# A change to a kernel

A Trainium2 kernel in Tile. Each change is traced through the code before it is run; then its result is given, and at the end why.

## The inputs

From the reference program:

~~~python
D_MODEL = 1024
BATCH = 1
SEQ = 256
DEPTH = 2
GRID_W = 64
CTX_LEN = 256
WIN_H = 8
WIN_W = 16
HD_A = 64
H_A = D_MODEL // 2 // HD_A
H_B = 4
DV_B = D_MODEL // 2 // H_B
DK_B = DV_B // 2
MLSTM_CHUNK = 64
HD_C = 128
H_C = D_MODEL // HD_C
KV_C = max(H_C // 4, 1)
Q_BLOCK = 128
ROPE_THETA = 10000.0
N_EXPERTS = 16
N_GROUPS = 4
EXP_PER_GROUP = N_EXPERTS // N_GROUPS
TOP_K = 2
D_FF_EXPERT = D_MODEL // 2
N_EVEN = (DEPTH + 1) // 2
N_ODD = DEPTH // 2
D_MIX = H_A * HD_A + H_B * DV_B
SIZES_EVEN = (H_A * HD_A, H_A * HD_A, H_A * HD_A,
              H_B * DK_B, H_B * DK_B, H_B * DV_B, H_B * DV_B, 4 * H_B)
D_IN_EVEN = sum(SIZES_EVEN)
SIZES_ODD = (H_C * HD_C, KV_C * HD_C, KV_C * HD_C)
D_IN_ODD = sum(SIZES_ODD)
EPS = 1e-6
NEG_BIG = -1e30
kernel_name = "hybrid_natten_mlstm_gqa_moe_prefix"
_drawn_inputs = setup_inputs
def setup_inputs(seed: int = 0) -> dict:
    key = jax.random.key(seed)
    ks = jax.random.split(key, 32)
    D = D_MODEL
    def nrm(k, shape, scale):
        return jax.random.normal(k, shape, jnp.float32) * scale
    i_b = nrm(ks[13], (N_EVEN, 2, H_B), 0.1)
    f_b = 3.0 + 3.0 * jax.random.uniform(ks[14], (N_EVEN, 2, H_B), jnp.float32)
    mlstm_gate_b = jnp.stack([i_b[:, 0], f_b[:, 0], i_b[:, 1], f_b[:, 1]], axis=1).reshape(N_EVEN, 4 * H_B)
    return {
        "x": nrm(ks[0], (BATCH, SEQ, D), 1.0),
        "c": nrm(ks[1], (BATCH, D), 1.0),
        "ctx": nrm(ks[2], (BATCH, CTX_LEN, D), 1.0),
        "c_ctx": nrm(ks[3], (D,), 1.0),
        "ada_w": nrm(ks[4], (DEPTH, D, 6 * D), 0.5 * D ** -0.5),
        "ada_b": nrm(ks[5], (DEPTH, 6 * D), 0.02),
        "norm_mix_g": 1.0 + nrm(ks[6], (DEPTH, D), 0.05),
        "norm_ffn_g": 1.0 + nrm(ks[7], (DEPTH, D), 0.05),
        "even_w_in": nrm(ks[8], (N_EVEN, D, D_IN_EVEN), D ** -0.5),
        "even_w_out": nrm(ks[9], (N_EVEN, D_MIX, D), D_MIX ** -0.5),
        "na_q_norm_g": 1.0 + nrm(ks[10], (N_EVEN, HD_A), 0.05),
        "na_k_norm_g": 1.0 + nrm(ks[11], (N_EVEN, HD_A), 0.05),
        "na_rpb": nrm(ks[12], (N_EVEN, H_A, 2 * WIN_H - 1, 2 * WIN_W - 1), 0.02),
        "mlstm_gate_b": mlstm_gate_b,
        "mlstm_norm_g": 1.0 + nrm(ks[15], (N_EVEN, H_B * DV_B), 0.05),
        "odd_w_in": nrm(ks[16], (N_ODD, D, D_IN_ODD), D ** -0.5),
        "odd_w_out": nrm(ks[17], (N_ODD, H_C * HD_C, D), (H_C * HD_C) ** -0.5),
        "gqa_q_norm_g": 1.0 + nrm(ks[18], (N_ODD, HD_C), 0.05),
        "gqa_k_norm_g": 1.0 + nrm(ks[19], (N_ODD, HD_C), 0.05),
        "router_w": nrm(ks[20], (D, N_EXPERTS), D ** -0.5),
        "router_b": nrm(ks[21], (N_EXPERTS,), 0.01),
        "exp_w1": nrm(ks[22], (DEPTH, N_EXPERTS, D, D_FF_EXPERT), D ** -0.5),
        "exp_w3": nrm(ks[23], (DEPTH, N_EXPERTS, D, D_FF_EXPERT), D ** -0.5),
        "exp_w2": nrm(ks[24], (DEPTH, N_EXPERTS, D_FF_EXPERT, D), D_FF_EXPERT ** -0.5),
    }
def setup_inputs(seed=0):
    import zlib
    import numpy as np
    out = dict(_drawn_inputs(seed))
    spreads = {}
    factors = {'na_q_norm_g': 8.0,
     'na_k_norm_g': 8.0,
     'na_rpb': 31.159,
     'mlstm_norm_g': 3.077,
     'gqa_q_norm_g': 8.0,
     'gqa_k_norm_g': 8.0}
    for name, (base, spread) in spreads.items():
        noise = np.random.default_rng([zlib.crc32(name.encode()), seed]).standard_normal(out[name].shape)
        drawn = base * np.exp(spread * noise) if base else spread * noise
        out[name] = __import__('jax').numpy.asarray(drawn.astype(out[name].dtype))
    for name, factor in factors.items():
        out[name] = (out[name] * factor).astype(out[name].dtype)
    return out
~~~

## The kernel

This version passes the check below. Parts that the changes do not touch are left out, as marked.

~~~python
import math
from contextlib import ExitStack
import concourse.bass as bass
import concourse.tile as tile
from concourse import mybir
F32 = mybir.dt.float32
F32R = mybir.dt.float32r
I32 = mybir.dt.int32
AF = mybir.ActivationFunctionType
OP = mybir.AluOpType
AX = mybir.AxisListType
PSUM = bass.MemoryType.PSUM
DRAM = bass.MemoryType.DRAM
P = 128
D = 1024
J = D // P
L = 256
S = 256
T = L + S
NB = T // P
H_A, HD_A = 8, 64
H_B, DK_B, DV_B = 4, 64, 128
H_C, HD_C, KV_C = 8, 128, 2
NE = 16
F = 512
EPS = 1e-6
NEG = -1e30
CAP, HALF = 128, 64
FAR = -3000.0
SMALL = (("c", (J, 2)), ("ada_b", (2, 6, J)), ("norm_mix", (2, J)), ("norm_ffn", (2, J)), ("na_q", (1,)), ("na_k", (1,)),
         ("mng", (H_B,)), ("gate_b", (1,)), ("rw", (J, 32)), ("rb", (NE,)), ("gqa", (2,)))
SMALLS = sum(math.prod(d) for _, d in SMALL)
CLR = 2
TA = 4
EARLY = [6,0,0,0,5,0,0,0]
BGA = [2]*4
BGM = [[0,1,0,1]]*4
RING3 = 4
DIRECT = 2
LOOPAT=1
LOOK1=4
A1T='a'
A1A=[2,2,2,2,1,0]
A1B=[0]*4
A1C=[2,1]*4
BGP=0
BGQ=0
# ... lines 48 to 54 stand in the diff
PBUF=3
YSB=2
ACB=1
AH1=0
# ... lines 59 to 65 stand in the diff
YT=11
# ... lines 67 to 73 stand in the diff
    with ctx:
        _model(tc, nc, ctx, A, out, dbg or {})
def _model(tc, nc, ctx, A, out, dbg):
    V, SC, PE, GP, SY = nc.vector, nc.scalar, nc.tensor, nc.gpsimd, nc.sync
    const = ctx.enter_context(tc.tile_pool(name="const", bufs=1, reuse_waits="tile"))
    ring = ctx.enter_context(tc.tile_pool(name="ring", bufs=RING1, reuse_waits="tile"))
    psum = ctx.enter_context(tc.tile_pool(name="psum", bufs=1, space=PSUM))
    dram = ctx.enter_context(tc.tile_pool(name="dram", bufs=1, space=DRAM))
    PB = {"a": 2, "t": 2, "o": 2, "pj": 1, "ad": 1}
    def pt_(shape, tag, dt=F32):
        return psum.tile(shape, dt, tag=tag, name=tag, bufs=PB[tag])
    def wt_(shape, tag, dt=F32):
        pool = cur["late"] if tag in cur.get("lt", ()) else cur["wk"]
        return pool.tile(shape, dt, tag=tag, name=tag, bufs=cur["wb"].get(tag, 1))
    cur = {}
    def dump(name, ap):
        if name in dbg:
            SY.dma_start(dbg[name], ap)
    rings = [ring] * RING1
    pinned = []
    def pin(d):
        if pinned and pinned[0] is nc.cur_bb:
            tc.add_manual_dep(d.ins, pinned[1], mybir.DependencyInfo(mybir.DependencyClass.NoSync, mybir.DependencyReason.DATA), reason="order")
        pinned[:] = [nc.cur_bb, d.ins.name]
    def slot_pool():
        rings.append(rings.pop(0))
        return rings[-1]
    def wslot():
        pool = slot_pool()
        return pool.tile([P, 2048], F32, tag="w", name="w")
    def wtile(src, a, c, pool=None, t=None):
        if t is None:
            t = (pool or slot_pool()).tile([P, 2048], F32, tag="w", name="w")
        t = t.rearrange("p (a c) -> p a c", a=a)
        pin(SY.dma_start(t, src))
        return t
    xst = ExitStack()
    xp = xst.enter_context(tc.tile_pool(name="xp", bufs=1, side="right", reuse_waits="tile"))
    XT = xp.tile([P, J, T], F32, name="XT")
    smt = const.tile([P, SMALLS], F32, name="smt")
    SY.dma_start(smt, A["smalls"])
    xsrc = A["xT"].rearrange("(j p) t -> p j t", p=P)
    SY.dma_start(XT, xsrc)
    small, at_ = {}, 0
    for name, dims in SMALL:
        n = math.prod(dims)
        t = smt[:, at_:at_ + n]
        if len(dims) > 1:
            ax = "abc"[:len(dims)]
            t = t.rearrange(f"p ({' '.join(ax)}) -> p {' '.join(ax)}", **dict(zip(ax, dims)))
        small[name] = t
        at_ += n
    jp = const.tile([P, P], F32, name="jp")
    GP.iota(jp, pattern=[[1, P]], base=0, channel_multiplier=-1, allow_small_or_imprecise_dtypes=True)
    slots = const.tile([P, P], F32, name="slots")
    GP.iota(slots, pattern=[[1, P]], base=0, channel_multiplier=0, allow_small_or_imprecise_dtypes=True)
    pidx = const.tile([P, 1], F32, name="pidx")
    GP.iota(pidx, pattern=[[0, 1]], base=0, channel_multiplier=1, allow_small_or_imprecise_dtypes=True)
    ident = const.tile([P, P], F32, name="ident")
    V.tensor_scalar(ident, jp, 0.0, None, op0=OP.is_equal)
    ones = const.tile([P, P], F32, name="ones")
    V.memset(ones, 1.0)
    pcol = const.tile([P, NB], F32, name="pcol")
    for b in range(NB):
        V.tensor_scalar(pcol[:, b:b + 1], pidx, float(b * P - 2 * T), None, op0=OP.add)
    home = const.tile([P, 1], F32, name="home")
    V.tensor_scalar(home, pidx, float(2 * T), None, op0=OP.add)
    sl = const.tile([P, J, 32], F32, name="sl")
    V.memset(sl, 0.0)
    SC.activation(sl[:, :, 0:2], small["c"], AF.Silu)
    tri = const.tile([P, P], F32, name="tri")
    V.tensor_scalar(tri, jp, 0.0, None, op0=OP.is_gt)
    maskf = const.tile([P, P], F32, name="maskf")
    V.tensor_scalar(maskf, jp, 0.0, NEG, op0=OP.is_lt, op1=OP.mult)
# ... lines 148 to 154 left out
    def rsqrt(dst, src, mul, shape):
# ... lines 156 to 159 left out
        for _ in range(3):
# ... lines 161 to 166 left out
    def turned(quads, n, tag="t"):
        qs = wt_([P, T], "y")[:, 0:n]
        V.tensor_copy(qs, quads)
# ... lines 170 to 173 left out
    def token_rstd():
        quads = pt_([P, T], "a")
        for j in range(J):
            square_sum(quads, j, "y")
        return rstd_of(quads)
    def square_sum(quads, j, tag, held=None):
        sq = wt_([P, T], tag)
        SC.activation(sq, XT[:, j, :], AF.Square)
        todo = {j: sq}
        if held is not None:
            held[j] = sq
            todo = dict(held) if len(held) == 4 else {}
        side_by_side((quads, i % 4, ones[:, 0:32], q, i < 4, i >= 4) for i, q in todo.items())
        if todo and held:
            held.clear()
# ... lines 189 to 194 left out
    def rstd_of(quads):
        n, nb = T, NB
        tp = turned(quads, n)
# ... lines 198 to 227 left out
    def splitw(w, eng=V):
        a, b = w.shape[1:] if len(w.shape) == 3 else (1, w.shape[1])
        both = []
        for tag in ("hi", "lo"):
            t = wt_([P, 1024], tag, F32R)[:, 0:a * b]
            both.append(t.rearrange("p (a b) -> p a b", a=a) if len(w.shape) == 3 else t)
        hi, lo = both
        SC.copy(hi, w)
        eng.tensor_tensor(lo, w, hi.bitcast(F32), op=OP.subtract)
        return hi, lo
# ... lines 238 to 374 left out
        V.tensor_copy(ctl[:, NX:NX + 1], inc[0:1, NE - 1:NE])
        return ext, inc
    def block_list(pool, ext, inc, cap, step, y):
        lst, num = y[:, NX * NE:(NE + 3) * NX].rearrange("p (t x) -> p t x", t=3), pool.tile([1, NX], I32, name="num")
        le = y[:, 0:NX * NE].rearrange("p (x e) -> p x e", e=NE)
        sq_ = [P, NX, NE]
        V.tensor_tensor(le, inc[:, None, :].to_broadcast(sq_), slots[:, 0:NX, None].to_broadcast(sq_), op=OP.is_le)
        V.tensor_reduce(lst[:, 0, :], le, axis=AX.X, op=OP.add)
        V.tensor_tensor(le, le, ext[:, None, :].to_broadcast(sq_), op=OP.mult)
        V.tensor_reduce(lst[:, 1, :], le, axis=AX.X, op=OP.add)
        V.tensor_tensor(lst[:, 2, :], slots[:, 0:NX], lst[:, 1, :], op=OP.subtract)
        V.tensor_tensor(le, slots[:, None, 0:NE].to_broadcast(sq_), lst[:, 0, :, None].to_broadcast(sq_), op=OP.is_equal)
        V.tensor_tensor(le, le, cap[:, None, :].to_broadcast(sq_), op=OP.mult)
        V.tensor_reduce(lst[:, 1, :], le, axis=AX.X, op=OP.add)
        V.scalar_tensor_tensor(lst[:, 2, :], lst[:, 2, :], float(step), lst[:, 1, :], op0=OP.mult, op1=OP.add)
        V.tensor_scalar(lst[:, 0, :], lst[:, 0, :], float(NE - 1), None, op0=OP.min)
        V.tensor_copy(num, lst[0:1, 0, :])
        return lst, num
    def experts(l):
        return (A["exp_w1"][l].rearrange("e (p j) f -> e p j f", p=P),
                A["exp_w3"][l].rearrange("e (p j) f -> e p j f", p=P),
                A["exp_w2"][l].rearrange("e (p j) d -> e p j d", p=P))
    below = const.tile([P, 4, 4], F32, name="below")
    V.tensor_tensor(below, slots[:, None, 0:4].to_broadcast([P, 4, 4]), slots[:, 0:4, None].to_broadcast([P, 4, 4]), op=OP.is_lt)
    V.tensor_scalar(below, below, -1.2e-38, None, op0=OP.mult)
    BIG = 6
    BLOCKS = [(0,), (1,), (8, 9), (2,), (3,), (10, 11), (4,), (5,), (12, 13), (6,), (7,), (14, 15)]
    class Stream:
        def __init__(self):
            self.w, self.ctl, self.reg, self.loaded = experts(0), None, {}, {}
            up = lambda i: [(l, x, q) for x in range(2) for q in range(2) for l in BLOCKS[i]]
            down = lambda i: [(l, 2, q) for q in range(2) for l in BLOCKS[i]]
            self.todo = [k for i in range(FIX) for k in up(i)] + [k for i in range(FIX) for k in down(i)]
            for i in range(FIX, len(BLOCKS) + 1):
                self.todo += (up(i) if i < len(BLOCKS) else []) + (down(i - 1) if i > FIX else [])
        def load(self):
            l, x, q = self.todo.pop(0)
            w = self.w[x]
            if l < FIX:
                src = w[l]
            else:
                if l not in self.reg:
                    c = NX + 1 + l
                    self.reg[l] = nc.values_load(self.ctl[0:1, c:c + 1], engines=[mybir.EngineType.SP], min_val=0, max_val=NE - 1)
                src = w[bass.ds(self.reg[l], 1)].rearrange("o p j f -> p (o j) f")
            m = 4 if x < 2 else 2
            self.loaded[l, x, q] = wtile(src[:, m * q:m * q + m, :], m, 2048 // m)
        def take(self, *key):
            while key not in self.loaded:
                self.load()
            return self.loaded[key]
    def moe_rows(finish, shift, rows, yacc, fst, st, rt, ahead1, stream):
        yr = None
        n, nb = T, NB
        w1, w3, w2 = experts(0)
        halves = {}
        def put_row(b, i, tp, r, shift):
            if i == 0:
                halves[b] = wt_([P, D], "xg")
            half = halves_of(halves[b], i)
            if i:
                V.scalar_tensor_tensor(half, tp, r, shift, op0=OP.mult, op1=OP.add)
                SY.dma_start(rows[b * P:(b + 1) * P, :], halves[b])
            else:
                SC.activation(half, tp, AF.Copy, scale=r)
                GP.tensor_tensor(half, half, shift, op=OP.add)
        cn = pt_([P, NE], "pj")
        def counts(msk):
            for b in range(nb):
                PE.matmul(cn, lhsT=ones, rhs=msk[:, b, :], start=(b == 0), stop=(b == nb - 1))
        pos, wts, turn_ = finish(rt, put_row, *shift, counts)
        bg(99)
        fst.close()
        cur["late"] = st.enter_context(tc.tile_pool(name="late0", bufs=1, side="right", reuse_waits="tile"))
# ... lines 449 to 456 stand in the diff
            m = pos.shape[-1]
            SC.copy(aux[:, :, :, 1], wts)
            V.tensor_tensor(aux[:, :, :, 2], wts, aux[:, :, :, 1].bitcast(F32), op=OP.subtract)
            V.tensor_tensor(aux[:, :, :, 0], pcol[:, :, None].to_broadcast([P, nb, m]), pos, op=OP.subtract)
        put_aux(aux[:, :, 0:FIX], pos[:, :, 0:FIX], wts[:, :, 0:FIX])
        V.tensor_scalar(aux[:, :, 0:FIX, 3], turn_[:, :, 0:FIX], float(T), None, op0=OP.mult)
        IDX, IDX2, WE, XG, XH, XL, H13, AC, AH, AL, BACK, Y = ({} for _ in range(12))
        is_small = lambda i: len(BLOCKS[i]) == 2
        def parts():
            for i in range(len(BLOCKS) + 1):
                if i < len(BLOCKS):
                    if is_small(i):
                        yield None
                    else:
                        for x in range(2):
                            for q in range(4):
                                w = stream.take(BLOCKS[i][0], x, q // 2)
                                yield splitw(w[:, 2 * (q % 2):2 * (q % 2) + 2, :], GP if i == 0 and x == 0 and q < PRE else V)
                if i:
                    if is_small(i - 1):
                        yield None
                    else:
                        for q in range(4):
                            yield splitw(stream.take(BLOCKS[i - 1][0], 2, q // 2)[:, q % 2, :])
        ahead, source = [], parts()
        def part():
            while len(ahead) <= LOOK and None not in ahead:
                ahead.append(next(source, None))
            return ahead.pop(0)
        def one_hot(i):
            ls = BLOCKS[i]
            m = len(ls)
            src = (pos if i < FIX else lpos)[:, :, ls[0]:ls[0] + m, None]
            oh = wt_([P, nb, P], "oh", F32R)
            V.tensor_tensor(oh.rearrange("p b (l r) -> p b l r", l=m), slots[:, None, None, 0:P // m].to_broadcast([P, nb, m, P // m]),
                            src.to_broadcast([P, nb, m, P // m]), op=OP.is_equal)
            return oh
        def slot_rows(oh, auxcol, idx, we, m=1):
            tb = pt_([P, 4 * m], "ad")
            for b in range(nb):
                PE.matmul(tb, lhsT=oh[:, b], rhs=auxcol(b), start=(b == 0), stop=(b == nb - 1))
            for i in range(m):
                s = slice(P // m * i, P // m * (i + 1))
                V.tensor_scalar(idx[s], tb[s, 4 * i:4 * i + 1], home[s], None, op0=OP.add)
                V.tensor_reduce(we[s], tb[s, 4 * i + 1:4 * i + 3], axis=AX.X, op=OP.add)
            return tb
        def way_back(ohs, back):
            bp = pt_([P, T], "pj")
            for b in range(nb):
                PE.transpose(bp[:, b * P:(b + 1) * P], ohs[:, b].bitcast(F32), ident)
            SC.copy(back, bp)
        def gather(idx):
            xg = wt_([P, D], "xg")
            GP.indirect_dma_start(out=xg, out_offset=None, in_=rows[:, :],
                                  in_offset=bass.IndirectOffsetOnAxis(ap=idx[:, :1], axis=0), bounds_check=T - 1, oob_is_err=False)
            return xg
        def scatter(ys, idx):
            GP.indirect_dma_start(out=yacc[:, :], out_offset=bass.IndirectOffsetOnAxis(ap=idx[:, :1], axis=0),
                                  in_=ys, in_offset=None, bounds_check=2 * T - 1, oob_is_err=False)
        def table(i):
            l, m = BLOCKS[i][0], len(BLOCKS[i])
            IDX[i], WE[i] = wt_([P, 1], "idx", I32), wt_([P, 1], "we")
            oh = one_hot(i)
            tb = slot_rows(oh, lambda b: aux[:, b, l:l + m, :], IDX[i], WE[i], m)
            if i not in DIR:
                IDX2[i] = wt_([P, 1], "idx2", I32)
                for k in range(m):
                    s = slice(P // m * k, P // m * (k + 1))
                    V.tensor_tensor(IDX2[i][s], tb[s, 4 * k + 3:4 * k + 4], IDX[i][s], op=OP.add)
            if i:
                XG[i] = gather(IDX[i])
            return oh
        def x_split(i, h, xt):
            s = slice(4 * h, 4 * h + 4)
# ... lines 531 to 561 left out
        def up(i):
            H13[i] = []
            for x in range(2):
                h_ = pt_([P, F], "o")
                H13[i].append(h_)
                if is_small(i):
                    if x == 0:
                        assert part() is None
                    for q in range(2):
                        ws = [stream.take(l, x, q) for l in BLOCKS[i]]
                        for k in range(4):
                            two_halves(h_, XH[i][:, 4 * q + k, :], [w[:, k, :] for w in ws], q + k == 0, 4 * q + k == J - 1)
                    continue
                for kk in range(4):
                    hi, lo = part()
                    for k in (2 * kk, 2 * kk + 1):
                        PE.matmul(h_, lhsT=XH[i][:, k, :], rhs=hi[:, k % 2, :], start=(k == 0), stop=False)
                        PE.matmul(h_, lhsT=XH[i][:, k, :], rhs=lo[:, k % 2, :], start=False, stop=False)
                        PE.matmul(h_, lhsT=XL[i][:, k, :], rhs=hi[:, k % 2, :], start=False, stop=(k == J - 1))
        def silu_product(ac, h1, h3):
            chunks = lambda t: t.rearrange("p (q k) -> p k q", k=4)
            a = ac.rearrange("p (k q) -> p k q", k=4)
            SC.activation(a, chunks(h1), AF.Silu)
            V.tensor_tensor(a, a, chunks(h3), op=OP.mult)
        def gated(i):
            AC[i] = wt_([P, F], "ac")
            silu_product(AC[i], *H13[i])
        def a_turn(i):
            at = pt_([P, 4, P], "pj")
            for k in range(4):
                PE.transpose(at[:, k, :], AC[i][:, k * P:(k + 1) * P], ident)
            if is_small(i):
                AH[i] = wt_([P, 4, P], "ah")
                SC.copy(AH[i], at)
                return
            AH[i], AL[i] = wt_([P, 4, P], "ah", F32R), wt_([P, 4, P], "al", F32R)
            SC.copy(AH[i], at)
            V.tensor_tensor(AL[i], at, AH[i].bitcast(F32), op=OP.subtract)
        DIR = range(len(BLOCKS) - DIRECT, len(BLOCKS))
        def down_(i):
            yp = [pt_([P, 512], "t") for _ in range(2)]
            if is_small(i):
                assert part() is None
            for k in range(4):
                if is_small(i):
                    ws = [stream.take(l, 2, k // 2)[:, k % 2, :] for l in BLOCKS[i]]
                else:
                    hi, lo = part()
                for c in range(2):
                    s = slice(c * 512, (c + 1) * 512)
                    if is_small(i):
                        two_halves(yp[c], AH[i][:, k, :], [w[:, s] for w in ws], k == 0, k == 3)
                        continue
                    PE.matmul(yp[c], lhsT=AH[i][:, k, :], rhs=hi[:, s], start=(k == 0), stop=False)
                    PE.matmul(yp[c], lhsT=AH[i][:, k, :], rhs=lo[:, s], start=False, stop=False)
                    PE.matmul(yp[c], lhsT=AL[i][:, k, :], rhs=hi[:, s], start=False, stop=(k == 3))
                yield
            if i in DIR:
                Y[i] = wt_([P, D], "ys" if i < DIR[-1] else "xh", F32R), wt_([P, D], "xg", F32R)
                for c in range(2):
                    yh, yl = (y[:, c * 512:(c + 1) * 512] for y in Y[i])
                    SC.activation(yh, yp[c], AF.Copy, scale=WE[i])
                    V.scalar_tensor_tensor(yl, yp[c], WE[i], yh.bitcast(F32), op0=OP.mult, op1=OP.subtract)
            else:
                ys = wt_([P, D], "ys")
                for c in range(2):
                    SC.activation(ys[:, c * 512:(c + 1) * 512], yp[c], AF.Copy, scale=WE[i])
                scatter(ys, IDX2[i])
            yield
        def residual0(j, ps):
            for m in range(2):
                s = slice(m * L, (m + 1) * L)
                V.scalar_tensor_tensor(XT[:, j, s], ps[:, s], mod[0][:, 5, j, m:m + 1], XT[:, j, s], op0=OP.mult, op1=OP.add)
        oh0 = table(0)
        nx = NX
        ctl = rt.tile([1, nx + 1 + NE], I32, name="ctl")
        stream.ctl = ctl
        space = rt.tile([P, (DYN + 3) * DYN], F32, name="space")
        rank, perm = ranked(cn, wt_([P, F], "ac"), space, ((FIX, 0, DYN),), ctl)
        cap = rt.tile([P, NE], F32, name="cap")
        V.memset(cap, float(CAP))
# ... lines 643 to 648 stand in the diff
        todo = nc.values_load(ctl[0:1, nx:nx + 1], min_val=0, max_val=nx)
        est = ExitStack()
        fb = est.enter_context(tc.tile_pool(name="fb0", bufs=1, reuse_waits="tile"))
        with tc.For_i(0, todo, 1) as it:
            lst, num = block_list(fb, ext, inc, cap, CAP, wt_([P, T], "y"))
            e = nc.values_load(num[0:1, bass.ds(it, 1)], min_val=0, max_val=NE - 1)
            off = fb.tile([P, 1], F32, name="off")
            V.tensor_copy(off, lst[:, 2, bass.ds(it, 1)])
            px = fb.tile([P, nb], F32, name="px")
            V.tensor_copy(px, pos[:, :, bass.ds(e, 1)].rearrange("p b o -> p (b o)"))
            V.tensor_scalar(px, px, off, None, op0=OP.subtract)
            wx = fb.tile([P, nb], F32, name="wx0")
            V.tensor_copy(wx, wts[:, :, bass.ds(e, 1)].rearrange("p b o -> p (b o)"))
            axx = fb.tile([P, nb, 1, 4], F32R, name="axx")
            V.memset(axx.bitcast(F32), 0.0)
            put_aux(axx, px[:, :, None], wx[:, :, None])
            idx, we = fb.tile([P, 1], I32, name="idxf"), fb.tile([P, 1], F32, name="wef")
            ohs = wt_([P, nb, P], "oh", F32R)
            V.tensor_tensor(ohs, slots[:, None, :].to_broadcast([P, nb, P]), px[:, :, None].to_broadcast([P, nb, P]), op=OP.is_equal)
            slot_rows(ohs, lambda b: axx[:, b, 0, :], idx, we)
            xg = gather(idx)
            back = wt_([P, T], "y")
            way_back(ohs, back)
            xs = wt_([P, D], "xg").rearrange("p (j r) -> p j r", j=J)
            for i in range(2):
                xt = pt_([P, 4, P], "a")
                for j in range(4):
                    PE.transpose(xt[:, j, :], xg[:, (4 * i + j) * P:(4 * i + j + 1) * P], ident)
                V.tensor_copy(xs[:, 4 * i:4 * i + 4], xt)
            hh = []
            for wsrc in (w1, w3):
                src = wsrc[bass.ds(e, 1)].rearrange("o p j f -> p (o j) f")
                h_ = pt_([P, F], "o")
                hh.append(h_)
                for kk in range(4):
                    w = wt_([P, 1024], "ys").rearrange("p (a b) -> p a b", a=2)
                    SY.dma_start(w, src[:, 2 * kk:2 * kk + 2, :])
                    for i in range(2):
                        k = 2 * kk + i
                        PE.matmul(h_, lhsT=xs[:, k, :], rhs=w[:, i, :], start=(k == 0), stop=(k == J - 1))
            ac = wt_([P, F], "ac")
            silu_product(ac, *hh)
            at = pt_([P, 4, P], "pj")
            for k in range(4):
                PE.transpose(at[:, k, :], ac[:, k * P:(k + 1) * P], ident)
            as_ = wt_([P, 4, P], "ah")
            V.tensor_copy(as_, at)
            src = w2[bass.ds(e, 1)].rearrange("o p j d -> p (o j) d")
            yp = [pt_([P, 512], "t") for _ in range(2)]
            for k in range(4):
                w = wt_([P, D], "ys")
                SY.dma_start(w, src[:, k, :])
                for c in range(2):
                    PE.matmul(yp[c], lhsT=as_[:, k, :], rhs=w[:, c * 512:(c + 1) * 512],
                              start=(k == 0), stop=(k == 3))
            ys = wt_([P, D], "ys")
            SC.activation(ys[:, 0:512], yp[0], AF.Copy, scale=we)
            V.tensor_scalar(ys[:, 512:], yp[1], we, None, op0=OP.mult)
            for j in range(J):
                o = pt_([P, T], "a")
                PE.matmul(o, lhsT=ys[:, j * P:(j + 1) * P], rhs=back, start=True, stop=True)
                residual0(j, o)
        est.close()
        table(1)
        y = wt_([P, T], "y")
        code = y[:, 2 * DYN * DYN:][:, 0:nb * NE].rearrange("p (b e) -> p b e", b=nb)
        V.scalar_tensor_tensor(code, turn_, 1024.0, pos, op0=OP.mult, op1=OP.add)
        for dst, src in ((lpos, code), (lwts, wts)):
            for b in range(0, nb, 2):
                t = y[:, 0:2 * DYN * DYN].rearrange("p (b r e) -> p b r e", b=2, r=DYN)
                for i in range(2):
                    V.tensor_tensor(t[:, i], perm, src[:, b + i, None, FIX:].to_broadcast([P, DYN, DYN]), op=OP.mult)
                V.tensor_reduce(dst[:, b:b + 2, FIX:], t, axis=AX.X, op=OP.add)
        with tc.issue_after(turned0.ins):
            lp, second = lpos[:, :, FIX:], aux[:, :, FIX:, 3]
            V.tensor_scalar(second, lp, 1024.0, float(T), op0=OP.is_ge, op1=OP.mult)
            V.scalar_tensor_tensor(lp, second.bitcast(F32), -1024.0 / T, lp, op0=OP.mult, op1=OP.add)
            put_aux(aux[:, :, FIX:], lp, lwts[:, :, FIX:])
            second = aux[:, :, FIX + BIG:, 0].rearrange("p b (i l) -> p b i l", l=2)[:, :, :, 1]
            V.tensor_scalar(second, second.bitcast(F32), float(-HALF), None, op0=OP.add)
            for _ in range(PRE, LOOK + 1):
                ahead.append(next(source))
            for i in range(2, LEAD):
                table(i)
        n_ = len(BLOCKS)
        for i in range(n_ + 1):
            if i < n_:
                up(i)
            if i + 1 < n_:
                x_turn(i + 1)
            if i == n_ - 1:
                backs = wt_([P, 2, T], "xg", F32R)
                for d in DIR:
                    BACK[d] = backs[:, DIR[-1] - d, :]
                    way_back(one_hot(d), BACK[d])
            if i == n_:
                while stream.todo:
                    stream.load()
                ahead1(AH1)
                yr = [wslot().rearrange("p (a c) -> p a c", a=2) for _ in range(4)]
                for b in (0, 2, 1, 3):
                    pin(SY.dma_start(yr[b], yacc[b * 2 * P:(b + 1) * 2 * P, :].rearrange("(a p) c -> p a c", p=P)))
                ahead1(6)
            dn = down_(i - 1) if i else iter(())
            next(dn, None)
            if i < n_:
                gated(i)
            next(dn, None)
            next(dn, None)
            if i < n_:
                a_turn(i)
            next(dn, None)
            next(dn, None)
            if i + LEAD < n_:
                table(i + LEAD)
        for b in range(2):
            for a in range(2):
                V.tensor_tensor(yr[b][:, a], yr[b][:, a], yr[2 + b][:, a], op=OP.add)
        acc = {}
        def put_back(j, es, first, last):
            for e in es:
                for y in Y[e]:
                    PE.matmul(acc[j], lhsT=y[:, j * P:(j + 1) * P], rhs=BACK[e], start=first, stop=last and y is Y[e][1],
                              skip_group_check=True)
                    first = False
        def sums(j):
            for b in range(nb):
                PE.matmul(acc[j][:, b * P:(b + 1) * P], lhsT=yr[b // 2][:, b % 2, j * P:(j + 1) * P], rhs=ident,
                          start=False, stop=b == nb - 1, skip_group_check=True)
        quads, held = pt_([P, T], "ad"), {}
        tags = ("a", "a", "o", "o", "pj", "t", "t", "a")
        for j0, j1 in ((0, 6), (6, 8)):
            for j in range(j0, j1):
                acc[j] = pt_([P, T], tags[j])
                put_back(j, DIR[:-1], True, False)
            for j in range(j0, j1):
                put_back(j, DIR[-1:], False, False)
            for j in range(j0, j1):
                sums(j)
                residual0(j, acc[j])
                square_sum(quads, j, "hi", held)
        return quads
    def moe_chip(finish, shift, fst, rt, rowp):
        n, nb = S, S // P
        w1, w3, w2 = experts(1)
        r_hi = rowp.tile([P, nb, D], F32R, name="r_hi")
        r_lo = rowp.tile([P, nb, D], F32R, name="r_lo")
        def put_row(b, i, tp, r, shift):
            t = wt_([P, F], "ac").rearrange("p (k q) -> p k q", k=J)
            hi, lo = halves_of(r_hi[:, b], i), halves_of(r_lo[:, b], i)
            V.scalar_tensor_tensor(t, tp, r, shift, op0=OP.mult, op1=OP.add)
            SC.copy(hi, t)
            GP.tensor_tensor(lo, t, hi.bitcast(F32), op=OP.subtract)
        cn = pt_([P, NE], "ad")
        def counts(msk):
            for b in range(nb):
                PE.matmul(cn, lhsT=ones, rhs=msk[:, b, :], start=(b == 0), stop=(b == nb - 1))
        pos, wts, _ = finish(rt, put_row, *shift, counts)
        fst.close()
        fb = fst.enter_context(tc.tile_pool(name="fb1", bufs=1, reuse_waits="tile"))
        if RING4:
            ring4 = fst.enter_context(tc.tile_pool(name="ring4", bufs=RING4, reuse_waits="tile"))
            rings.extend([ring4] * RING4)
        acc = [pt_([P, 2, S], t) for t in ("a", "a", "t", "t")]
        for t in acc:
            PE.matmul(t, lhsT=zero, rhs=zero[:, None, :].to_broadcast([P, 4, P]), start=True, stop=False, skip_group_check=True)
        QUART = HALF // 2
        MED = 5
        LAST = FIX + 1 + MED
        SMALL0 = LAST + 1
        LANES = SMALL0 + DYN - 1 - MED
        GROUPS = [(0, 1), (9, 10), (2, 3), (11, 12), (4, 5), (13, 14), (6, 7), (15, 16), (LAST,)]
        OH, X = {}, {}
        def pick(src, *parts):
            total = sum(len(ps) * width for ps, width in parts)
            ohs = wt_([P, nb, 4 * HALF], "oh", F32R)[:, :, 0:total]
            x = wt_([P, J, 4 * HALF], "x")[:, :, 0:total]
            at_ = 0
            for ps, width in parts:
                m = len(ps)
                oh = ohs[:, :, at_:at_ + m * width].rearrange("p b (l r) -> p b l r", r=width)
                V.tensor_tensor(oh, slots[:, None, None, 0:width].to_broadcast([P, nb, m, width]),
                                src[:, :, ps[0]:ps[-1] + 1, None].to_broadcast([P, nb, m, width]), op=OP.is_equal)
                for i, p in enumerate(ps):
                    OH[p], X[p] = (oh, i), x[:, :, at_ + i * width:at_ + (i + 1) * width]
                at_ += m * width
            yield from picked(ohs, x, total)
        def picked(oh, x, cols):
            nj = 1 << (512 // cols).bit_length() - 1
            for q in range(J // nj):
                xt = pt_([P, nj, cols], "pj")
                for jj in range(nj):
                    j = nj * q + jj
                    for b in range(nb):
                        for r in (r_hi, r_lo):
                            PE.matmul(xt[:, jj], lhsT=r[:, b, j * P:(j + 1) * P], rhs=oh[:, b],
                                      start=(b == 0 and r is r_hi), stop=(b == nb - 1 and r is r_lo))
                SC.copy(x[:, nj * q:nj * q + nj], xt)
                yield
        def up(hs, xs, load):
            for half in range(2):
                ws = [load(), load()]
                for h, x in zip(hs, xs):
                    for i in range(4):
                        k = 4 * half + i
                        for c in range(2):
                            PE.matmul(h[64 * c:64 * c + 64, :], lhsT=x[:, k, :], rhs=ws[c][:, i, :],
                                      start=(k == 0), stop=(k == J - 1))
        def up_small(h, xs, load):
            for half in range(2):
                ws = [[load(), load()] for _ in xs]
                for i in range(4):
                    k = 4 * half + i
                    side_by_side((h, 2 * c + e, xs[e][:, k, :], ws[e][c][:, i, :], k == 0, k == J - 1)
                                 for e in range(2) for c in range(2))
        def gated(h):
            ac = wt_([P, F], "ac")
            chunks = lambda t: t.rearrange("p (q k) -> p k q", k=4)
            a = ac[64:128].rearrange("p (k q) -> p k q", k=4)
# ... lines 868 to 879 left out
        def down_pair(both, load, shared):
            y = [pt_([P, 512], "o") for _ in range(2)]
            ws = {(q, i): load() for q in range(2) for i in range(2 - shared)}
# ... lines 883 to 889 left out
        def down_small(a, load):
            y = pt_([P, 512], "o")
            for q in range(2):
                ws = [load() for _ in range(2)]
# ... lines 894 to 897 left out
        def down_one(a, load):
            y = pt_([P, 512], "o")
            for q in range(2):
                w = load()
# ... lines 902 to 950 left out
        tiles, early = pass_tiles(), []
        load = lambda: early.pop(0) if early else wtile(*next(tiles))
        srcs = [next(tiles) for _ in range(12)]
# ... lines 954 to 980 left out
        for _ in first:
# ... lines 982 to 1024 left out
        def further():
            todo = nc.values_load(ctl[0:1, nx:nx + 1], min_val=0, max_val=nx)
            with tc.For_i(0, todo, 1) as it:
# ... lines 1028 to 1039 left out
                for _ in picked(oh, x, HALF):
# ... lines 1041 to 1056 left out
                load = lambda: wtile(*srcs.pop(0))
                h = pt_([P, F], "o")
                up([h], [x], load)
                y = down_one(a_turn(gated(h)), load)
# ... lines 1061 to 1069 left out
        for es in GROUPS:
# ... lines 1071 to 1074 left out
            elif shared:
                hs = [pt_([P, F], "o") for _ in es]
                up(hs, [X[e] for e in es], load)
                acs = [gated(h) for h in hs]
                put_back(*prev, False)
            else:
                for e in es[0:1] if small else es:
                    h = pt_([P, F], "o")
                    if small:
                        up_small(h, [X[e] for e in es], load)
                    else:
                        up([h], [X[e]], load)
# ... lines 1087 to 1089 left out
            if es == GROUPS[-2]:
                h = pt_([P, F], "o")
                up([h], [X[LAST]], load)
# ... lines 1093 to 1096 left out
            for _ in range(before):
                next(picks)
            if len(es) == 2:
                if not small:
                    ats.append(a_turn(acs[1]))
                ys = [down_small(ats[0], load)] if small else down_pair(ats, load, shared)
                for _ in range(after):
                    next(picks)
                prev = (*weighted(ys, we), backs)
        for c in range(2):
            w, y = load(), pt_([P, 256], "o")
# ... lines 1108 to 1129 left out
    qz = [zp.tile([P, 2, T], F32, tag="qz", name="qz", bufs=5) for _ in range(4)]
    oa_hi, oa_lo = {}, {}
    mqz = [zp.tile([P, T], F32, tag="mqz", name="mqz", bufs=H_B) for _ in range(H_B)]
    mo = [zp.tile([P, T], F32, tag="mo", name="mo", bufs=H_B) for _ in range(H_B)]
    wk = m0.enter_context(tc.tile_pool(name="wk", bufs=2, reuse_waits="tile"))
    cur.update(wk=wk, wb={"hi": 2, "lo": 2, "y": 3, "p": 3, "mx": 4, "sm": 4, "rd": 4, "rn": 2})
    rstd = token_rstd()
    for _ in ada_group(0, 0):
# ... lines 1138 to 1169 left out
    at = ExitStack()
# ... lines 1171 to 1175 left out
    def mm3(ps, hi, lo, xhi, xlo, first, last, flip=False):
        f = (lambda a, b, **k: PE.matmul(ps, lhsT=b, rhs=a, **k)) if flip else (lambda a, b, **k: PE.matmul(ps, lhsT=a, rhs=b, **k))
        f(hi, xhi, start=first, stop=False)
        f(lo, xhi, start=False, stop=False)
        f(hi, xlo, start=False, stop=last)
    first = [pt_([P, T], t) for t in ("pj", "o")]
    for k in range(J):
        for ps, (hi, lo) in zip(first, parts):
            mm3(ps, hi[:, k, :], lo[:, k, :], h_hi[k], h_lo[k], k == 0, k == J - 1)
    def proj_fm(w, m, tag="pj"):
        hi, lo = splitw(w[:, :, m * P:(m + 1) * P])
        ps = pt_([P, T], tag)
        for k in range(J):
            mm3(ps, hi[:, k, :], lo[:, k, :], h_hi[k], h_lo[k], k == 0, k == J - 1)
        return ps
    def proj_tm(c0, put):
        ps = [pt_([P, 512], t) for t in ("pj", "o", "a", "o")]
        for kk in range(4):
# ... lines 1194 to 1196 left out
            hi, lo = splitw(w[:, i0:i0 + 2, :])
            for i in range(2):
                k = 2 * kk + i
                for b in range(NB):
                    s = slice(b * P, (b + 1) * P)
                    mm3(ps[b], hi[:, i, :], lo[:, i, :], h_hi[k][:, s], h_lo[k][:, s], k == 0, k == J - 1, flip=True)
# ... lines 1203 to 1209 left out
    def bg(n):
        for _ in range(n):
# ... lines 1212 to 1214 left out
    for c, r in enumerate((rq, rk)):
        quads, sqs = pt_([P, T], "a"), []
# ... lines 1217 to 1232 left out
        side_by_side((quads, m, hsel, sq, True, True) for m, sq in enumerate(sqs))
        tp = turned(quads, T)
# ... lines 1235 to 1246 left out
    def attention(pr):
        nb_ = ap.tile([P, 2, 6, 64], F32, tag="nab", name="nab", bufs=2)
        SY.dma_start(nb_, A["nabias"][:, 2 * pr:2 * pr + 2])
        for lat in range(2):
            nk = 4 if lat else 2
            pT = [ap.tile([P, 4, 256], F32, tag="pT", name="pT", bufs=2) for _ in range(2)]
# ... lines 1253 to 1292 left out
    def gates():
        wg = wt_([P, J, 16], "wg")
        SY.dma_start(wg, w_in[:, :, 3072:3088])
        ghi, glo = (wt_([P, J * P], t, F32R).rearrange("p (j c) -> p j c", j=J) for t in ("hi", "lo"))
        V.memset(ghi.bitcast(F32), 0.0)
        V.memset(glo.bitcast(F32), 0.0)
        for r in range(2):
            src = wg.rearrange("p j (r fi x) -> p j r fi x", r=2, fi=2)[:, :, r]
            hi, lo = (t.rearrange("p j (fi r x) -> p j r fi x", fi=2, r=2)[:, :, r, :, 0:4] for t in (ghi, glo))
            SC.copy(hi, src)
            V.tensor_tensor(lo, src, hi.bitcast(F32), op=OP.subtract)
# ... lines 1304 to 1370 left out
    for pr in range(4):
# ... lines 1372 to 1375 left out
        for _ in range(2):
            next(filler, None)
            bg(BGA[pr])
    for _ in filler:
# ... lines 1380 to 1468 left out
    def out_part(xs, k0, nk, tags):
        for m in range(J):
# ... lines 1471 to 1473 left out
            hi, lo = splitw(w[:, :, m * P - c0:m * P - c0 + P])
            ps = pt_([P, T], tags[m % len(tags)])
            for k in range(nk):
                mm3(ps, hi[:, k, :], lo[:, k, :], *xs(k), k == 0, k == nk - 1)
# ... lines 1478 to 1500 left out
    rings[R2AT:R2AT] = [more.enter_context(tc.tile_pool(name="ring2", bufs=RING2, side="right", reuse_waits="tile"))] * RING2
# ... lines 1502 to 1509 left out
    for j, _ in enumerate(parts_[6]):
# ... lines 1511 to 1514 left out
        for _ in range(EARLY[j]):
            stream0.load()
    m0.close()
    st = ExitStack()
    rt = st.enter_context(tc.tile_pool(name="rt0", bufs=1, reuse_waits="tile"))
    wk = st.enter_context(tc.tile_pool(name="ew0", bufs=2, reuse_waits="tile"))
    cur.update(wk=wk, wb={"y": 1, "xg": 4, "xh": XHB, "xl": XHB, "ys": YSB, "hi": HLB, "lo": HLB, "oh": 2, "ah": 2, "al": 2, "ac": ACB, "idx": 6, "idx2": 6, "we": 6},
# ... lines 1522 to 1527 left out
    quads = moe_rows(finish, shift_, rows, yacc, fst, st, rt, ahead1, stream0)
# ... lines 1529 to 1531 left out
    ring2 = ctx.enter_context(tc.tile_pool(name="ring2b", bufs=RINGB, side="right", reuse_waits="tile"))
# ... lines 1533 to 1535 left out
    cur.update(wk=wk, lt=(), wb={"hi": 2, "lo": 2, "x": XB, "y": 2, "sq": SQB, "p": PBUF, "mx": 4, "sm": 4, "pT": 2})
# ... lines 1537 to 1549 left out
    def normed(m):
        for j in range(J):
            x, y = (wt_([P, L], "x") for _ in range(2))
# ... lines 1553 to 1559 left out
    q1 = [c1.tile([P, S], F32, tag="q1", name="q1", bufs=H_C) for _ in range(H_C)]
# ... lines 1561 to 1566 left out
    def head(hi, lo, dst, g, t0, tag):
        n = T - t0
        ps = pt_([P, n], tag)
        for k in range(J):
            mm3(ps, hi[:, k, :], lo[:, k, :], h_hi[k][:, t0:], h_lo[k][:, t0:], k == 0, k == J - 1)
# ... lines 1572 to 1585 left out
    def heads(todo, tags, other=iter(())):
# ... lines 1587 to 1596 left out
        for i, h in enumerate(todo):
# ... lines 1598 to 1605 left out
            for _ in range(4):
# ... lines 1607 to 1615 left out
    def values():
        w = first_w[1280]
        ps = [pt_([P, 256], t) for t in ("pj", "o", "ad", "o")]
        for half in range(2):
            hi, lo = splitw(w[:, 4 * half:4 * half + 4, :])
            for i in range(4):
                k = 4 * half + i
                for b in range(NB):
                    s = slice(b * P, (b + 1) * P)
                    mm3(ps[b], hi[:, i, :], lo[:, i, :], h_hi[k][:, s], h_lo[k][:, s], k == 0, k == J - 1, flip=True)
# ... lines 1626 to 1652 left out
    def out_half1(k0):
        for c in range(2):
            w = wtile(w_out1[:, k0:k0 + 4, c * 512:(c + 1) * 512], 4, 512)
            for m in range(4):
                hi, lo = splitw(w[:, :, m * P:(m + 1) * P])
                ps = pt_([P, S], ("pj", "o")[m % 2] if k0 else "pj")
                for k in range(4):
                    mm3(ps, hi[:, k, :], lo[:, k, :], o_hi[k0 + k], o_lo[:, k0 + k, :], k == 0, k == 3)
# ... lines 1661 to 1666 left out
    rstd = rstd_of(quads)
    for _ in normed(1):
        pass
    for i, _ in enumerate(front):
# ... lines 1671 to 1682 left out
    for _ in qs:
# ... lines 1684 to 1698 left out
    *_, shift = moe_shift(1, 1, frp, "pj", B2)
# ... lines 1700 to 1702 left out
    for j, _ in enumerate(out_half1(4)):
# ... lines 1704 to 1706 left out
    rt = st.enter_context(tc.tile_pool(name="rt1", bufs=1, reuse_waits="tile"))
# ... lines 1708 to 1777 left out
~~~

## The check

Each version is built for the chip and then run in the instruction-level simulator with its race detector on. The run must end, and the outputs must be finite and agree with the reference within bounds. A version can fail by a data race, a semaphore race, a deadlock, NaN or inf, wrong values, a read of memory that it has not written, or a refusal by the build. The simulator fills memory that was never written with NaN and refuses most reads of bytes that still belong to an earlier tile. Tile gives a tile its slot at its first write; tiles of one tag take their slots in the order in which the code first writes them, while other ready work may be reordered; a deadlock over slots is found when the kernel is built. The race detector takes semaphore waits and drains, with what follows from them, as order. Queue order serves between TensorE's matmuls and transposes, except in the row-tile case below; on another engine it does not order a compute instruction's write after an earlier compute instruction's read, whatever the distance. It also counts as data races, when nothing orders them, two engines on one PSUM bank and 32-partition quadrant, reads included; two matmuls from different row tiles of one tiling mode into one bank and quadrant; and two Pool instructions in which different Q7 cores both read or both write the same 16 partitions, the cores being counted from each operand's start partition. A wait on an engine's compute instruction covers its earlier compute instructions. Most reads of SBUF or PSUM bytes last written under another tensor's name are refused, padding included.

## Change 1, to the kernel above

~~~diff
--- before.py
+++ after.py
@@ -48,7 +48,7 @@
 PRE=2
 YS=1
 ADP=[0]*8
-RINGX=1
+RINGX=2
 PIN=1
 XB=4
 SQB=2
@@ -59,7 +59,7 @@
 XHB=1
 RINGB=3
 R2AT=1
-HLB=4
+HLB=3
 OHP=0
 RING4=2
 XS=7
@@ -67,7 +67,7 @@
 R3AT=9
 LEAD=4
 PSP=()
-RING1, RING2, LOOK = 6, 5, 3
+RING1, RING2, LOOK = 6, 5, 2
 def model(tc, A, out, dbg=None):
     nc = tc.nc
     ctx = ExitStack()
@@ -449,8 +449,7 @@
         if RINGX:
             ringx = st.enter_context(tc.tile_pool(name="ringx", bufs=RINGX, side="right", reuse_waits="tile"))
             rings[:0] = [ringx] * RINGX
-            for _ in range(RINGX):
-                stream.load()
+            stream.load()
         aux = rt.tile([P, nb, NE, 4], F32R, name="aux")
         lpos, lwts = rt.tile([P, nb, NE], F32, name="lpos"), rt.tile([P, nb, NE], F32, name="lwts")
         def put_aux(aux, pos, wts):
@@ -643,6 +642,8 @@
         V.tensor_scalar(cap[:, FIX:], rank, BIG - 0.5, float(CAP - HALF), op0=OP.is_lt, op1=OP.mult)
         V.tensor_scalar(cap[:, FIX:], cap[:, FIX:], float(HALF), None, op0=OP.add)
         ext, inc = blocks_beyond(rt, cn, cap, CAP, n, ctl)
+        for _ in range(RINGX - 1):
+            stream.load()
         turned0 = x_first(oh0)
         for _ in range(PRE):
             ahead.append(next(source))
~~~

### Trace

1. The diff, in order.
 - `RINGX=2`: pool `ringx`, tag "w", goes from one [P, 2048] F32 slot to two, on the right side.
 - `HLB=3`: tags "hi" and "lo" of pool `ew0` go from four slots to three.
 - `LOOK` 3 to 2: fewer split weight parts are kept in `ahead`.
 - `stream.load()` runs once where `ringx` opens, no longer RINGX times.
 - `for _ in range(RINGX - 1): stream.load()` comes after `blocks_beyond` and before `x_first(oh0)`.

2. Space. One "w" slot is 2048 * 4 = 8192 bytes per partition. One "hi" slot is 1024 * 4 = 4096 bytes, and "lo" the same, so 8192 bytes go. While both pools are open the sum does not change.

3. Ring order. `rings[:0] = [ringx] * RINGX` puts two entries in front. The load at the opening pops the first and appends it. The next pop takes the second `ringx` entry, provided that no other slot is taken in between; the printed lines up to `blocks_beyond` show none. Each pool appears as often as it has slots, so every slot is reused after one full turn. How `ringx` leaves `rings` after `st` closes is in lines left out.

4. Does the later load need a key whose register is not ready? `EARLY` sums to 6 + 5 = 11 loads, and the load at the opening makes 12. The added load is the 13th. `todo` begins with `up(i)` for i below FIX, and those keys have `l < FIX`, so the source is static. FIX itself is not printed. If the 13th key were dynamic, `stream.ctl` has already been set before `ranked`, and `ctl` is written there and in `blocks_beyond`, ahead of this load in program order. It writes through `SY.dma_start`, which is legal into SBUF. This closes as far as the printed lines reach.

5. Do the expert parts fit three slots? `range(PRE)` appends 2 and `range(PRE, LOOK + 1)` appends 1, so `ahead` holds 3 pairs. `part()` with `len(ahead) <= 2` does not append at 3; it pops one and leaves 2. The matmuls on that pair are issued, and the next `part()` appends a third pair into the slot those matmuls release. Live pairs: 3, 3, 3. In a middle trip the count is the same, and a `None` stops the filling. At the end `next(source, None)` yields `None` and nothing is allocated. Three slots suffice here. The overflow loop uses "y", "oh", "xg", "ys", "ac" and "ah", never "hi" or "lo".

6. Who else takes "hi" in this phase? At the end of `moe_rows` stands `square_sum(quads, j, "hi", held)` with `held = {}`. The phase's `wb` has `"hi": HLB`, and `wt_` passes `bufs=cur["wb"].get(tag, 1)`, which is now 3. A `late` pool would get the same count.

7. Trips of that loop. In `square_sum`, `sq = wt_([P, T], tag)` is followed by `SC.activation(sq, XT[:, j, :], AF.Square)`, then `held[j] = sq` and `todo = dict(held) if len(held) == 4 else {}`.
 - j=0: `held` has 1, `todo` is empty, no reader. Slot one is taken.
 - j=1: 2 held, no reader. Slot two.
 - j=2: 3 held, no reader. Slot three.
 - j=3: the activation writes a fourth "hi" tile before `side_by_side` issues the first reader of the other three.
 
 Can an earlier slot be free for j=3? All three slots are held by j=0, 1 and 2. Each tile is released after all its accessors, and `dict(held)` at j=3 makes every one of them an operand of `side_by_side`.

8. Can the readers go first? The generator's four items include `sq` of j=3, and `quads` receives them in a call placed after the activation. The readers of j=0 to 2 come in that call; item 3 itself needs the activation. Is a reader of j=0 free to run before the activation of j=3, being independent of its data? The issue order of the body of `side_by_side` is left out. The slot, however, is wanted by a write that precedes those readers in the code, and the tile's release stands behind them. With four slots the fourth write needed none of those releases; with three it does. The second batch, j=4 to 7, repeats the demand for four.

9. Remaining places. `gates`, `proj_fm` and `out_part` run under other `wb` dicts with "hi": 2 and never see `HLB`. No new PSUM access and no new semaphore pattern appears; Tile emits the waits. The removed load only moves later.

10. Weighing. Space, ring rotation and the lookahead balance. The batch of four squares in a tag with three slots does not: the write of the fourth tile waits for a release that comes only from matmuls issued after it. This is independent of input data and is found when slots are assigned. The forecast is a deadlock over the "hi" slots at the build.

Verdict before the run: it deadlocks (chance of passing: 4 in 100).

### Result

The version deadlocked.

~~~text
DeadlockException: Deadlock detected!
Tile hi_5785 (needed by I-5786, InstActivation from kernel.py::181) is waiting for a slot of tag 'hi' (without tag= or offset=, a tile's tag is its name) of pool 'ew0' (bufs=3); all of that tag's slots are held by hi_5761, hi_5769, hi_5777.
Tile w_6116 (needed by I-6117, InstDMACopy from kernel.py::108) is waiting for a slot of tag 'w' (without tag= or offset=, a tile's tag is its name) of pool 'ring2b' (bufs=3); all of that tag's slots are held by w_6034, w_6040, w_6110.
If the tiles on a line above must be live at the same time, raise bufs= for their tag or give some of them another tag.
  line 1775, in kernel: with _tile.TileContext(nc) as tc:
~~~

## Trying a fix

Step 7 found this fault: `HLB=3` gives "hi" of `ew0` three slots. The squares of j=0, 1 and 2, hi_5761, hi_5769 and hi_5777, fill them, and hi_5785, j=3, waits. A repair must spread each four over two tags.

~~~diff
--- before.py
+++ after.py
@@ -788,5 +788,5 @@
                 sums(j)
                 residual0(j, acc[j])
-                square_sum(quads, j, "hi", held)
+                square_sum(quads, j, ("hi", "lo")[j % 2], held)
         return quads
     def moe_chip(finish, shift, fst, rt, rowp):
~~~

Each batch of four now holds two "hi" and two "lo" tiles, within three slots each. A square takes 2048 of a slot's 4096 bytes, so no space is added, and `ahead` is drained by then. The ring2b line of the message is likely downstream of the first. The main risk lies in the ring: thirteen entries instead of twelve shift which pools serve `yr`, and the pool changes after `moe_rows` stand in lines left out. Chance of passing: 66 in 100.

The patched version passed the check.

The run confirms the build, the order and the values with the two tags in the simulator; nothing was run on a chip. The patch cures the fault and keeps every line of the change. Two tags were not the only possible repair, as "must" in the try says: the message also names raising `bufs=` for the tag, which here would mean a fourth slot again and would take back part of the change. It adds no wait beyond slot reuse, now in "lo" as well. That `ahead` is drained by then follows from the printed `parts()`. The ring, named as the main risk, rested on left-out lines; the check found no fault there.

## Why change 1 failed

The deciding rule is Tile's: slots are given at first write, in code order within a tag, and a tile is released only after all its accessors. Before the change `HLB=4` protected `square_sum(quads, j, "hi", held)`, with one slot for each of the four squares that `held` collects before their first reader. The wait on 'ring2b' was likely a consequence, since it is gone with the first.

On a chip. The build stops while the instructions are being ordered, so no program exists and nothing reaches a chip.

The trace in hindsight. The forecast was right, and by the real cause. Step 7 decided it. Step 8 left open whether the readers could go first, with the body of `side_by_side` left out; the result settles that they could not.

Step 9 is false in "The removed load only moves later". With `RINGX=1` the kernel before the change made one load at the opening. The changed version still makes one there, and `range(RINGX - 1)` adds one more after `blocks_beyond`. So the 13th load, until now left to a later call of `load`, comes earlier. This does not touch the finding.

Steps 3 and 4 rested in part on left-out lines, for how `ringx` leaves `rings` and for the size of FIX. The patched version keeps the second `ringx` slot and the added load and passes, so neither point hid a fault that the check finds. Step 5's three live pairs recount correctly, and the same run bears them out with `HLB=3` and `LOOK` at 2.

To carry over. When a change lowers the bufs of a shared tag, check every user of that tag, including helpers that take it as an argument, and count the tiles that a batching helper writes before it issues their first reader.
